# A change to a kernel

A Trainium2 kernel in Tile. Each change is traced through the code before it is run; then its result is given, and at the end why.

## The inputs

From the reference program:

~~~python
D_MODEL = 1024
BATCH = 1
SEQ = 256
DEPTH = 1
CHUNK = 64
M_HEADS = 4
M_HEAD_DIM = D_MODEL // M_HEADS
M_WIDTH = M_HEADS * M_HEAD_DIM
CONV_K = 4
SGU_BLOCK = 128
SGU_GROUPS = 4
SGU_WIDTH = D_MODEL
SGU_GROUP_DIM = SGU_WIDTH // SGU_GROUPS
D_FF = 2816
PROJ_SIZES = (M_WIDTH, M_WIDTH, M_WIDTH, M_WIDTH, M_HEADS, M_HEADS, 2 * SGU_WIDTH, D_MODEL, D_MODEL)
N_PROJ = 4 * M_WIDTH + 2 * M_HEADS + 2 * SGU_WIDTH + 2 * D_MODEL
RMS_EPS = 1e-6
LN_EPS = 1e-5
DEPTH_2 = 2
N_EVEN = (DEPTH_2 + 1) // 2
N_ODD = DEPTH_2 // 2
N_SUB = 3
FFN_RES = 0.5
D_FF_2 = ((8 * D_MODEL // 3 + 127) // 128) * 128
POOL_WINDOWS = (2, 4, 8, 16)
POOL_GROUPS = len(POOL_WINDOWS)
POOL_DIM = D_MODEL // 2
POOL_GROUP_DIM = POOL_DIM // POOL_GROUPS
D_SSM = D_MODEL
SSD_HEADDIM = 64
SSD_HEADS = D_SSM // SSD_HEADDIM
SSD_GROUPS = 2
D_STATE = 128
CONV_DIM = D_SSM + 2 * SSD_GROUPS * D_STATE
SSD_CHUNK = 128
IN_AB = POOL_DIM + D_SSM + CONV_DIM + SSD_HEADS
OUT_AB = POOL_DIM + D_SSM
def setup_inputs(seed=0):
    out = dict(first_inputs(seed))
    for name, value in second_inputs(seed + 1).items():
        if name != "x":
            out[name + "_2"] = value
    return out
def setup_inputs(seed=0):
    import zlib
    import numpy as np
    out = dict(_drawn_inputs(seed))
    spreads = {}
    factors = {'mlstm_conv_b': 8.0,
     'mlstm_b_igate': 8.0,
     'mlstm_head_norm_g': 4.352,
     'sgu_norm_g': 4.095,
     'sgu_norm_b': 8.0,
     'ffn2_norm_g': 3.075,
     'pool_scale_2': 7.122,
     'ssd_conv_b_2': 8.0,
     'ssd_d_2': 8.0,
     'ssd_norm_g_2': 4.354,
     'mla_q_norm_g_2': 8.0,
     'mla_kv_norm_g_2': 8.0}
    for name, (base, spread) in spreads.items():
        noise = np.random.default_rng([zlib.crc32(name.encode()), seed]).standard_normal(out[name].shape)
        drawn = base * np.exp(spread * noise) if base else spread * noise
        out[name] = __import__('jax').numpy.asarray(drawn.astype(out[name].dtype))
    for name, factor in factors.items():
        out[name] = (out[name] * factor).astype(out[name].dtype)
    return out
~~~

## The kernel

This version passes the check below. Parts that the changes do not touch are left out, as marked.

~~~python
from contextlib import ExitStack
import numpy as np
import concourse.bass as bass
import concourse.tile as tile
from concourse import mybir
F32 = mybir.dt.float32
F32R = mybir.dt.float32r
AF = mybir.ActivationFunctionType
ALU = mybir.AluOpType
PSUM = bass.MemoryType.PSUM
P = 128
D = 1024
# ... lines 13 to 28 stand in the diff
    def rows(c):
        return [("rows", wout, idx, k) for k in (2 * c, 2 * c + 1)]
    plan = []
    for c in range(NCH):
        plan += cols(c)
        if 0 < c < NCH - 2:
            plan += rows(c - 1)
    return plan + rows(NCH - 3) + rows(NCH - 2) + rows(NCH - 1)
# ... lines 37 to 41 left out
def _mix_plan():
# ... lines 43 to 53 left out
    return plan + [("rows", "w_mix_out", (0,), k) for k in range(8)]
def _ssd_plan():
    w = "ab_w_in_2"
    plan = _chunk(w, (0,), [(0, 512)])
    for c, tiles in enumerate(((8, 9, 10, 11, 0, 1, 2, 3), (4, 5, 6, 7))):
# ... lines 59 to 61 left out
    return plan + [("rows", "ab_w_out_2", (0,), k) for k in range(12)]
def _mla_plan():
# ... lines 64 to 74 left out
    return plan + [("rows", "mla_w_o_2", (0,), k) for k in range(8)]
STAGES = [
    ("ffn1", _ffn_plan("ffn1_w_in", "ffn1_w_out", (0,))),
# ... lines 78 to 88 left out
def _size(u):
    return D if u[0] == "rows" else u[5] * sum(b - a for a, b in u[3])
def _block(u, arrays):
    w = arrays[u[1]][u[2]]
    if u[0] == "rows":
        return w[u[3] * P:(u[3] + 1) * P]
    k, nk = u[4], u[5]
    rows = w[k * P:(k + nk) * P]
    cols = np.concatenate([rows[:, a:b] for a, b in u[3]], axis=1)
    return cols.reshape(nk, P, -1).transpose(1, 0, 2).reshape(P, -1)
# ... lines 99 to 101 left out
def pack_weights(units, arrays):
    total = sum(_size(u) for u in units) * P
    out = np.empty(total, np.float32)
    off = 0
    for grp in groups(len(units)):
        pair = [units[i] for i in grp]
        n = sum(_size(u) for u in pair)
        view = out[off:off + P * n].reshape(P, n)
# ... lines 110 to 115 left out
def pack_mod(a):
    return np.ascontiguousarray(
        a.reshape(2, D, 9, 8, P).transpose(0, 2, 3, 4, 1)).reshape(144, P, D)
def _pk(v):
    return np.ascontiguousarray(v.reshape(-1, P).T)
def _rep(v):
    return np.ascontiguousarray(np.broadcast_to(v.reshape(1, -1), (P, v.size)))
def _skinny(w):
    return np.ascontiguousarray(w.reshape(8, P, -1).transpose(1, 0, 2)).reshape(P, -1)
VEC = [
    ("g_ffn1", lambda a: _pk(a["ffn1_norm_g"]), 8),
# ... lines 127 to 130 left out
    ("mconv_w", lambda a: np.ascontiguousarray(
        a["mlstm_conv_w"][0].reshape(4, 16, P).transpose(2, 1, 0)).reshape(P, 64), 64),
    ("mconv_b", lambda a: _pk(a["mlstm_conv_b"]), 16),
    ("b_if", lambda a: np.concatenate([_rep(a["mlstm_b_igate"][0]), _rep(a["mlstm_b_fgate"][0])], axis=1), 8),
    ("b_s", lambda a: np.ascontiguousarray(a["sgu_b_s"][0].T), 4),
    ("w_if", lambda a: _skinny(a["w_mix_in"][0][:, MIX_IF:MIX_IF + 8]), 64),
    ("sconv_w", lambda a: np.ascontiguousarray(
        a["ssd_conv_w_2"][0].reshape(4, 12, P).transpose(2, 1, 0)).reshape(P, 48), 48),
# ... lines 139 to 148 left out
VOFF = {}
_o = 0
for _n, _f, _w in VEC:
    VOFF[_n] = (_o, _w)
    _o += _w
NVEC = _o
def pack_vec(a):
    return np.concatenate([f(a) for _, f, _ in VEC], axis=1)
def pack_rows(a):
    return np.stack([a["mlstm_head_norm_g"][0], a["sgu_norm_g"][0], a["sgu_norm_b"][0], a["final_norm_g"],
                     a["final_norm_g_2"], a["c_2"][0]])
def constants():
    ident = np.eye(P, dtype=np.float32)
    tri = np.triu(np.ones((P, P), np.float32))
    neg = np.triu(np.full((P, P), NEG, np.float32), 1)
    inv = (ROPE_THETA ** (-np.arange(0, 32, 2, dtype=np.float64) / 32)).astype(np.float32)
    band = np.zeros((P, 4, 3, P), np.float32)
    s = np.arange(S)[:, None]
    t = np.arange(S)[None, :]
    for g, win in enumerate((2, 4, 8, 16)):
        full = np.where((s <= t) & (s > t - win), 1.0 / np.minimum(t + 1.0, win), 0.0) - (s == t)
# ... lines 170 to 172 left out
    return ident, np.concatenate([tri, neg, _rep(inv)], axis=1), band.reshape(P, -1)
class Builder:
    RAW_BUFS = 3
    MAIN = 6
    LAG = 1
    LAGS = (2, 4, 5, 6)
    SLOTS = ((1, 1, 1, 2, 2),)
    AHEAD = 2
    NB = (7, 0, 6)
    PEND = 2
# ... lines 183 to 188 stand in the diff
    FFN_AT = (3, 2)
    SSD_HELD = 5
    SSD_FAST = 4
    SSD_GRANT = 2
    SSD_AT = {"d3": 4, "dec": 7, "pool": 4, "pool2": 6, "exp": (10, 11), "cb": 6, "mmul": (12, 14), "y1": (12, 19),
              "y2": (15, 20), "y3a": (13, 19), "y3b": (17, 21), "zpost": (18, 23), "ytr": (21, 26), "silu": 1, "xt": 3}
    def __init__(self, ctx, tc, aps, stages):
        self.tc, self.nc, self.ctx, self.aps = tc, tc.nc, ctx, aps
# ... lines 197 to 202 left out
        for gi, grp in enumerate(self.groups):
# ... lines 204 to 209 left out
        self.raws = {}
        self.next_raw = 0
        self.next_split = 0
        self.taken = 0
        self.freed = 0
        self.ready = {}
        self.where = {}
        self.main_free = self.MAIN
# ... lines 218 to 224 left out
        self.clock = 0
# ... lines 226 to 237 left out
        self.pend = None
        self.rstd = [None, None]
    def pool(self, name, bufs, space=None):
# ... lines 241 to 243 left out
    def slot(self, i, shape, dtype, name):
        return self.p_slot.tile(shape, dtype, tag="s%d" % i, name=name)
    def _load_raw(self):
        i = self.next_raw
        o, n = self.offs[i]
        t = self.p_raw.tile([P, 2 * D], F32, tag="raw", name="raw")
        self.nc.sync.dma_start(out=t[:, 0:n], in_=self.aps["wts"][o:o + P * n].rearrange("(p n) -> p n", p=P))
        self.raws[i] = t
        self.next_raw += 1
    def grant(self, slots):
        used = set(self.where.values()) | {w for _, w in self.recycle}
# ... lines 255 to 261 left out
    def _recycle(self, force=False):
        while self.recycle and (force or self.recycle[0][0] <= self.clock):
            w = self.recycle.pop(0)[1]
            if w is None:
                self.main_free += 1
            elif w in self.granted:
                self.extra_free.append(w)
    def _split_one(self):
        u = self.next_split
        gi, base, last = self.group_of[u]
        while self.next_raw <= gi:
            self._load_raw()
        n = _size(self.units[u])
        src = self.raws[gi][:, base:base + n]
        if self.main_free:
            self.main_free -= 1
            self.where[u] = None
            t = self.p_split.tile([P, 2, DP], F32R, tag="sp", name="sp")
        else:
            w = self.extra_free.pop(0)
            self.where[u] = w
            t = self.slot(w, [P, 2, DP], F32R, "sx") if w < 8 else None
        if t is None:
            hi, lo = (self.p_gate.tile([P, D], F32R, tag="gate", name="sg") for _ in range(2))
        else:
            a, b = SHIFT if self.units[u][0] == "cols" and self.units[u][5] == 8 else (0, 0)
            hi, lo = t[:, 0, a:a + D], t[:, 1, b:b + D]
        self.nc.scalar.activation(out=hi[:, 0:n], in_=src, func=AF.Copy)
        self.nc.vector.tensor_tensor(out=lo[:, 0:n], in0=src, in1=hi[:, 0:n], op=ALU.subtract)
        self.ready[u] = (hi, lo)
        self.next_split += 1
        if last:
            del self.raws[gi]
            while self.next_raw < len(self.offs) and len(self.raws) < self.RAW_BUFS:
                self._load_raw()
    def pump(self, most=99):
        while most and self.next_split < len(self.units) and (self.main_free or self.extra_free):
            self._split_one()
            most -= 1
    def take(self):
        u = self.taken
        while self.next_split <= u:
            if not (self.main_free or self.extra_free):
                self._recycle(True)
            self._split_one()
        self.taken += 1
        return self.ready.pop(u)
    def free(self):
        self.recycle.append((self.clock + self.LAG, self.where.pop(self.freed)))
        self.freed += 1
        self.tick()
    def tick(self):
        self.clock += 1
        self._recycle()
        if not self.paused:
            self.pump(1 if self.slow and self.next_split - self.taken >= 5 else 2)
# ... lines 318 to 323 left out
    def after(self, n, f):
        self.todo.append((self.clock + n, self.seq, f))
        self.seq += 1
    def run_due(self, force=False):
        while True:
            due = sorted(x for x in self.todo if force or x[0] <= self.clock)
# ... lines 330 to 333 left out
    def _mod_load(self):
        t = self.p_mraw.tile([P, D], F32, tag="mraw", name="mraw")
        self.nc.sync.dma_start(out=t, in_=self.aps["mod"][self.mod_next_raw])
# ... lines 337 to 341 left out
    def mod_one(self):
# ... lines 343 to 351 left out
        src = self.mod_raw.pop(i)
        acc = self.mod_acc
        nc.vector.scalar_tensor_tensor(out=src, in0=src, scalar=1.0, in1=self.c_act, op0=ALU.mult, op1=ALU.mult,
# ... lines 355 to 360 left out
    def mod_finish(self, seg, acc):
# ... lines 362 to 365 left out
        if part % 3 == 2:
# ... lines 367 to 371 left out
            self.after(4, fin)
# ... lines 373 to 377 left out
    def mod_bcast(self, seg, v):
        nc = self.nc
        g = self.p_gate.tile([P, D], F32, tag="gate", name="gate")
        for h in range(2):
            ps = self.tp()
            for j in range(4):
                k = 4 * h + j
                nc.tensor.transpose(ps[:, j * P:(j + 1) * P], v[:, k:k + 1].to_broadcast([P, P]), self.ident)
            nc.scalar.activation(out=g[:, h * 512:(h + 1) * 512], in_=ps, func=AF.Copy,
                                 scale=(1.0 if seg % 9 == 5 else 0.5))
        self.mod_gate[seg] = g
    def mod_need(self, seg):
        while self.mod_piece < (seg + 1) * 8:
# ... lines 391 to 396 stand in the diff
    def mm(self):
        return self.p_ps.tile([P, 512], F32, tag="mm", name="mm")
    def tp(self):
        return self.p_ps.tile([P, 512], F32, tag="tp", name="tp")
    def scr(self, name="scr"):
        return self.p_xn.tile([P, D], F32, tag="xn", name=name)
    def small(self, n, name="sm"):
        return self.p_small.tile([P, n], F32, tag="sm%d" % n, name=name)
    def rsqrt(self, src, n=1):
        out = self.small(n, "rs")
        self.nc.gpsimd.tensor_tensor(out=out, in0=src, in1=self.mhalf[:, 0:n], op=ALU.pow)
        return out
    def row_bc(self, i, out):
        self.nc.sync.dma_start(out=out, in_=self.aps["rows"][i].partition_broadcast(P))
    def row_gate(self, i):
        t = self.p_gate.tile([P, D], F32, tag="gate", name="row")
        self.row_bc(i, t)
        return t
    def mm3(self, out, ah, al, bh, bl, first, last):
        nc = self.nc
        nc.tensor.matmul(out, ah, bh, start=first, stop=False)
        nc.tensor.matmul(out, ah, bl, start=False, stop=False)
        nc.tensor.matmul(out, al, bh, start=False, stop=last)
    def setup(self):
        nc = self.nc
        self.p_const = self.pool("const", 1)
        self.p_misc = self.pool("misc", 1)
        self.p_raw = self.pool("rawp", self.RAW_BUFS)
        self.p_split = self.pool("split", self.MAIN)
        self.p_slot = self.pool("slot", 1)
        self.p_xT = self.pool("xT", 1)
        self.p_x = self.pool("x", 1)
        self.p_xn = self.pool("xn", 2)
        self.p_mraw = self.pool("mrawp", 3)
        self.p_gate = self.pool("gate", 3)
        self.p_vec = self.pool("mvec", 8)
# ... lines 433 to 464 stand in the diff
        nc = self.nc
        ss = self.small(2, "ss")
        for h in range(2):
            sl = slice(h * 512, (h + 1) * 512)
            nc.scalar.activation(out=junk[:, sl], in_=src[:, sl], func=AF.Square, scale=1.0 / 32.0,
                                 accum_out=ss[:, h:h + 1])
        ms = self.small(1, "ms")
        nc.vector.scalar_tensor_tensor(out=ms, in0=ss[:, 0:1], scalar=RMS_EPS, in1=ss[:, 1:2], op0=ALU.add,
                                       op1=ALU.add)
        return ms, ss
    def scaled(self, out, src, r):
        for h in range(2):
            sl = slice(h * 512, (h + 1) * 512)
            self.nc.vector.tensor_scalar(out=out[:, sl], in0=src[:, sl], scalar1=r, scalar2=None, op0=ALU.mult)
    def norm_a(self, t, nx, halves=(0, 1)):
        nc = self.nc
        x, fg = self.x[t], nx["end"]
        if nx["fold"]:
            return x
        if 0 in halves:
            self.stat = self.scr("xn"), self.small(2, "ss"), self.small(2, "sg")
        xn, ss, sg = self.stat
        for h in halves:
            sl = slice(h * 512, (h + 1) * 512)
            nc.scalar.activation(out=xn[:, sl], in_=x[:, sl], func=AF.Square, scale=1.0 / 32.0,
                                 accum_out=ss[:, h:h + 1])
            if fg is not None:
                nc.vector.tensor_tensor(out=x[:, sl], in0=x[:, sl], in1=fg[:, sl], op=ALU.mult)
                nc.scalar.activation(out=xn[:, sl], in_=x[:, sl], func=AF.Square, scale=1.0 / 32.0,
                                     accum_out=sg[:, h:h + 1])
        if 1 not in halves:
            return None
        ms = self.small(1, "ms")
        nc.vector.scalar_tensor_tensor(out=ms, in0=ss[:, 0:1], scalar=RMS_EPS, in1=ss[:, 1:2], op0=ALU.add,
                                       op1=ALU.add)
        if fg is None:
            self.scaled(xn, x, self.rsqrt(ms))
            return xn
        m2 = self.small(1, "m2")
        nc.vector.tensor_tensor(out=m2, in0=sg[:, 0:1], in1=sg[:, 1:2], op=ALU.add)
        nc.vector.scalar_tensor_tensor(out=m2, in0=ms, scalar=RMS_EPS, in1=m2, op0=ALU.mult, op1=ALU.add)
        r2 = self.rsqrt(m2)
        r = self.rsqrt(ms)
# ... lines 508 to 514 stand in the diff
        banks = []
        for b in range(2):
            ps = self.tp().rearrange("p (k t) -> p k t", k=4)
            for j in range(4):
                k = 4 * b + j
                nc.tensor.transpose(ps[:, j, :], src[:, k * P:(k + 1) * P], self.ident)
# ... lines 521 to 531 stand in the diff
                                            op=ALU.mult)
                nc.scalar.activation(out=vb[1][:, j], in_=banks[1][:, j], func=AF.Copy, scale=g[:, 4 + j:5 + j])
            else:
                nc.vector.tensor_scalar(out=vb[0][:, j], in0=banks[0][:, j], scalar1=g[:, j:j + 1],
                                        scalar2=sh[:, j:j + 1], op0=ALU.mult, op1=ALU.add)
                nc.scalar.activation(out=vb[1][:, j], in_=banks[1][:, j], func=AF.Identity, scale=g[:, 4 + j:5 + j],
                                     bias=sh[:, 4 + j:5 + j])
        for b in range(2):
# ... lines 540 to 547 stand in the diff
            nc.gpsimd.tensor_tensor(out=r, in0=ms, in1=self.mhalf[:, 0:1], op=ALU.pow)
            self.rstd[t] = r
    def new_xT(self):
        self.xh = self.p_xT.tile([P, 8, S], F32R, tag="xh", name="xh")
        self.xl = self.p_xT.tile([P, 8, S], F32R, tag="xl", name="xl")
    def residual(self, t, accs, gate, halves=(0, 1)):
        nc = self.nc
        x = self.x[t]
        for h in halves:
            sl = slice(h * 512, (h + 1) * 512)
            if isinstance(gate, float):
                nc.vector.scalar_tensor_tensor(out=x[:, sl], in0=accs[h], scalar=gate, in1=x[:, sl], op0=ALU.mult,
                                               op1=ALU.add)
            else:
                nc.vector.tensor_tensor(out=accs[h], in0=accs[h], in1=gate[:, sl], op=ALU.mult)
                nc.vector.tensor_tensor(out=x[:, sl], in0=accs[h], in1=x[:, sl], op=ALU.add)
    def mod_start(self):
        self.row_bc(5, self.c_act)
        for i in range(3):
# ... lines 567 to 581 stand in the diff
            hi, lo = units[i]
            ah, al = lhs(k, t)
            for h in range(2):
                sl = slice(h * 512, (h + 1) * 512)
                nc.tensor.matmul(accs[t][h], ah, hi[:, sl], start=(k == 0), stop=False)
                nc.tensor.matmul(accs[t][h], ah, lo[:, sl], start=False, stop=False)
                if k == last:
                    nc.tensor.matmul(accs[t][h], al, hi[:, sl], start=False, stop=True)
            if k != last:
                for h in range(2):
                    sl = slice(h * 512, (h + 1) * 512)
                    nc.tensor.matmul(accs[t][h], al, hi[:, sl], start=False, stop=False)
            if release:
                self.free()
            if hooks and i in hooks:
                hooks[i]()
    def out_unit(self, lhs, accs, k, last):
        u = self.take()
        self.out_pass([u], lhs, accs, 0, [k], last, False)
        self.out_pass([u], lhs, accs, 1, [k], last, True)
    def finish(self, lhs, accs, ks, last, gate, nxt, hooks=None, units=None):
        gate = gate()
        nx = nxt()
        n = len(ks)
        if units is None:
            units = [self.take() for _ in ks]
            self.out_pass(units, lhs, accs, 0, ks, last, False, hooks)
        if nx is not None:
            self.residual(0, accs[0], gate)
        else:
            self.last_tile(0, [(0, 512, accs[0][0], None), (512, D, accs[0][1], None)], gate)
            rest = self.tp()[:, 0:256]
            def project(a, b, acc, first):
                for u, k in zip(units, ks):
                    ah, al = lhs(k, 1)
                    self.mm3(acc, ah, al, u[0][:, a:b], u[1][:, a:b], first and k == ks[0], k == last)
            self.last_tile(1, [(0, 512, accs[1][0], lambda acc: project(0, 512, acc, False)),
                               (512, D, accs[1][1], lambda acc: project(512, 768, acc[:, 0:256], False)),
                               (768, D, rest, lambda acc: project(768, D, acc, True))], gate)
            return
        s0 = self.norm_a(0, nx)
# ... lines 623 to 630 left out
        hook(self.NB[1] if nx["fold"] else self.NB[2] if nx["end"] is not None else self.NB[0],
             lambda: self.norm_b(0, s0, nx))
        hook(h0, lambda: (self.residual(1, accs[1], gate, (0,)), self.norm_a(1, nx, (0,))))
# ... lines 634 to 637 left out
        s1 = self.norm_a(1, nx, (1,))
        self.pend = lambda: self.norm_b(1, s1, nx)
        self.slow = True
    def out_half_pass(self, units, lhs, acc, t, ks, last, early, hooks):
        order = [(i, h) for i in range(early) for h in range(2)]
        order += [(i, h) for h in range(2) for i in range(early, len(ks))]
        for step, (i, h) in enumerate(order):
            hi, lo = units[i]
            ah, al = lhs(ks[i], t)
            sl = slice(h * 512, (h + 1) * 512)
            self.mm3(acc[h], ah, al, hi[:, sl], lo[:, sl], ks[i] == 0, ks[i] == last)
            if h:
                self.free()
            for f in hooks.get(step, ()):
                f()
    def last_tile(self, t, pieces, gate):
        nc = self.nc
        x, xn = self.x[t], self.scr("xn")
        n = len(pieces)
        ss = self.small(n, "sl")
        for i, (a, b, acc, run) in enumerate(pieces):
            if run is not None:
                run(acc)
            sl = slice(a, b)
            nc.vector.tensor_tensor(out=acc, in0=acc, in1=gate[:, sl], op=ALU.mult)
            nc.vector.tensor_tensor(out=x[:, sl], in0=acc, in1=x[:, sl], op=ALU.add)
            if i < n - 1:
                sl = slice(a, min(b, pieces[i + 1][0]))
            nc.scalar.activation(out=xn[:, sl], in_=x[:, sl], func=AF.Square, scale=1.0 / 32.0,
# ... lines 667 to 669 left out
            if i == n - 1:
                ms = self.small(1, "ms")
                nc.vector.scalar_tensor_tensor(out=ms, in0=ss[:, i - 1:i], scalar=RMS_EPS, in1=ss[:, i:i + 1],
                                               op0=ALU.add, op1=ALU.add)
                r = self.rsqrt(ms)
            nc.vector.tensor_tensor(out=x[:, sl], in0=x[:, sl], in1=self.fg[:, sl], op=ALU.mult)
        m = 640
        out = self.aps["out"][t * P:(t + 1) * P]
        nc.vector.tensor_scalar(out=xn[:, 0:m], in0=x[:, 0:m], scalar1=r, scalar2=None, op0=ALU.mult)
        nc.scalar.activation(out=xn[:, m:D], in_=x[:, m:D], func=AF.Copy, scale=r)
        nc.sync.dma_start(out=out[:, 0:m], in_=xn[:, 0:m])
        nc.scalar.dma_start(out=out[:, m:D], in_=xn[:, m:D])
    def in_chunk(self, outs, nk, n, lhs, first=False, then=None):
        nu = nk // 2
        units = [None] * nu
        def part(o, units, t, i, m):
            hi, lo = units[i]
            for j in range(2):
                k = 2 * i + j
                ah, al = lhs(k, t)
                self.mm3(o[t][:, 0:m], ah, al, hi[:, j * m:(j + 1) * m], lo[:, j * m:(j + 1) * m], k == 0,
                         k == nk - 1)
        if first:
            p, self.pend = self.pend, None
            units = [self.take() for _ in range(nu)]
# ... lines 695 to 701 left out
            if then is not None and self.clock:
                for i in range(max(0, min(self.AHEAD, nu - 1, self.next_split - self.taken))):
                    self.ahead.append(self.take())
                    part(then[0], self.ahead, 0, i, then[1])
            for i in range(nu):
                part(outs, units, 1, i, n)
                self.free()
# ... lines 709 to 712 left out
        for i in range(nu):
            if i >= n_ahead:
                units[i] = self.take()
                part(outs, units, 0, i, n)
            part(outs, units, 1, i, n)
            self.free()
    def x_lhs(self, k, t):
        sl = slice(t * P, (t + 1) * P)
# ... lines 721 to 726 stand in the diff
        accs = [[None, None], [None, None]]
        row = [None]
        def hT(c):
            return hbuf[c % 2][:, (c // 2) % 2]
        def post(c, outs):
            for t in range(2):
                sg = buf[:, t]
                h = buf[:, 2 + 2 * (c % 3) + t]
                if fold:
                    nc.scalar.activation(out=sg, in_=outs[t][:, 0:256], func=AF.Silu, scale=self.rstd[t])
                    nc.vector.scalar_tensor_tensor(out=h, in0=outs[t][:, 256:512], scalar=self.rstd[t], in1=sg,
# ... lines 738 to 741 left out
        def trans(c):
            dst = hT(c)
            for t in range(2):
                h = buf[:, 2 + 2 * (c % 3) + t]
                ps = self.tp()[:, 0:256].rearrange("p (k t) -> p k t", k=2)
                for j in range(2):
                    nc.tensor.transpose(ps[:, j, :], h[:, j * P:(j + 1) * P], self.ident)
                hi, lo = (dst[:, i, :, t * P:(t + 1) * P] for i in range(2))
                nc.scalar.activation(out=hi, in_=ps, func=AF.Copy)
# ... lines 751 to 770 stand in the diff
            g, u = (o.rearrange("p (m t) -> p m t", m=2) for o in outs)
            if fold:
                r = row[0].unsqueeze(1).to_broadcast([P, 2, S])
                nc.vector.tensor_tensor(out=sg, in0=g, in1=r, op=ALU.mult)
                nc.scalar.activation(out=sg, in_=sg, func=AF.Silu)
                nc.vector.tensor_tensor(out=h, in0=u, in1=r, op=ALU.mult)
                nc.vector.tensor_tensor(out=h, in0=h, in1=sg, op=ALU.mult)
            else:
                nc.scalar.activation(out=sg, in_=g, func=AF.Silu)
                nc.vector.tensor_tensor(out=h, in0=u, in1=sg, op=ALU.mult)
        def chan_split(c):
            h, dst = buf[:, 2 + 2 * (c % 3):4 + 2 * (c % 3)], hT(c)
            nc.scalar.activation(out=dst[:, 0], in_=h, func=AF.Copy)
            nc.vector.tensor_tensor(out=dst[:, 1], in0=h, in1=dst[:, 0], op=ALU.subtract)
        def lhs(k, t):
            d = hT(k // 2)
            sl = slice(t * P, (t + 1) * P)
# ... lines 788 to 806 stand in the diff
            if c == 1:
                units = [self.take(), self.take()]
                self.out_pass(units, lhs, accs, 0, [0, 1], last, False)
                self.out_pass(units, lhs, accs, 1, [0, 1], last, True)
            elif 0 < c < NCH - 2:
# ... lines 812 to 818 stand in the diff
            if c == NCH - 3:
                self.mod_rate = 0.0
        self.revoke()
        self.finish(lhs, accs, list(range(last - 5, last + 1)), last, gate, nxt, {0: lambda: chan_split(NCH - 1)})
    def conv_a(self, ps, tmp, w, b):
        nc = self.nc
        nc.scalar.activation(out=tmp, in_=ps, func=AF.Identity, scale=w[:, 3:4], bias=b)
# ... lines 826 to 828 left out
    def m_tile(self):
        hi, lo = self.take()
        ps = self.mm()[:, 0:S]
        for k in range(8):
            sl = slice(k * P, (k + 1) * P)
            self.mm3(ps, hi[:, sl], lo[:, sl], self.xh[:, k, :], self.xl[:, k, :], k == 0, k == 7)
        return ps
    def skinny(self, name, n):
        nc = self.nc
        w = self.p_misc.tile([P, 2, 128], F32R, tag="skw", name="skw")[:, :, 0:8 * n]
        nc.scalar.activation(out=w[:, 0], in_=self.v(name), func=AF.Copy)
        nc.vector.tensor_tensor(out=w[:, 1], in0=self.v(name), in1=w[:, 0], op=ALU.subtract)
        buf = self.p_misc.tile([16, S], F32, tag="skT", name="skT")[0:n]
        def project():
            ps = self.tp()[0:n, 0:S]
            for k in range(8):
                sl = slice(k * n, (k + 1) * n)
                self.mm3(ps, w[:, 0, sl], w[:, 1, sl], self.xh[:, k], self.xl[:, k], k == 0, k == 7)
            nc.scalar.activation(out=buf, in_=ps, func=AF.Copy)
        def turn():
            ps = self.tp()
# ... lines 850 to 864 left out
    def misc(self, shape, name):
        return self.p_misc.tile(shape, F32, tag=name, name=name)
    def mix(self, gate, nxt, fold):
# ... lines 868 to 870 left out
        qT = self.slot(0, [P, 8, S], F32, "qT")
        kT = self.slot(1, [P, 8, S], F32, "kT")
        vx = self.slot(2, [P, 2112], F32, "vx")[:, 0:2056].rearrange("p (t h d) -> p t h d", t=2, h=4)
        tok = self.misc([P, 16], "tok")
# ... lines 875 to 879 left out
        def g1():
            ps = if_run()
            nc.vector.tensor_tensor(out=ifs, in0=ps.rearrange("p (t c) -> p t c", t=2),
                                    in1=self.v("b_if").unsqueeze(1).to_broadcast([P, 2, 8]), op=ALU.add)
# ... lines 884 to 886 left out
            nc.scalar.activation(out=y, in_=y, func=AF.Exp, scale=-1.0)
            self.log1p(y, w, p)
            nc.vector.scalar_tensor_tensor(out=f, in0=f, scalar=0.0, in1=p, op0=ALU.min, op1=ALU.subtract)
        def g2():
            gw = st["gw"] = self.slot(4, [4, 6, S], F32, "gw")
            ps = self.tp()
# ... lines 893 to 899 left out
            nc.vector.tensor_tensor(out=gw[:, 3], in0=ps[0:4, 0:S], in1=gw[:, 2], op=ALU.subtract)
# ... lines 901 to 903 left out
        def g3():
            gw = st["gw"]
            ps = self.tp()
# ... lines 907 to 909 left out
            nc.vector.tensor_copy(out=tok, in_=ps[:, 0:16])
        def g4(h):
            E = st["E"]
            ps = self.tp()
            nc.tensor.matmul(ps[:, 0:S], self.ident[0:4, h:h + 1].to_broadcast([4, P]), st["gw"][:, 4], start=True,
# ... lines 915 to 985 left out
        for h in range(4):
# ... lines 987 to 995 left out
            if h == 0:
                rows = st["rows"] = self.slot(7, [P, 2, D], F32, "rows")
# ... lines 998 to 1004 left out
        rows = st["rows"]
# ... lines 1006 to 1023 left out
        def s1(t):
# ... lines 1025 to 1098 left out
    def ssd(self, gate, nxt, fold):
# ... lines 1100 to 1202 left out
        outs = [self.mm(), self.mm()]
# ... lines 1204 to 1227 left out
        T = self.SSD_AT
# ... lines 1229 to 1263 left out
        def ytr(g, t):
# ... lines 1265 to 1273 left out
            hi, lo = (yT[g][:, i, :, t * P:(t + 1) * P] for i in range(2))
# ... lines 1275 to 1280 left out
        for g, tiles in enumerate(((8, 9, 10, 11, 0, 1, 2, 3), (4, 5, 6, 7))):
# ... lines 1282 to 1291 left out
        def lhs(k, t):
            src, j = (yp, k) if k < 4 else (yT[(k - 4) // 4], (k - 4) % 4)
            sl = slice(t * P, (t + 1) * P)
            return src[:, 0, j, sl], src[:, 1, j, sl]
        held = self.SSD_HELD
# ... lines 1297 to 1305 left out
    def rope_tables(self, wait=0):
# ... lines 1307 to 1309 left out
        pos_i = self.pos_i
        pos = self.misc([P, 2], "pos")
# ... lines 1312 to 1322 left out
        for _ in range(5):
# ... lines 1324 to 1335 left out
        self.after(wait, last) if wait else last()
# ... lines 1337 to 1348 left out
    def mla(self, gate, nxt, fold):
        nc = self.nc
        scale = 1.0 / float(np.sqrt(96.0))
# ... lines 1352 to 1360 left out
        def q_split(c, t):
# ... lines 1362 to 1368 left out
            hi, lo = (a[:, 3 * c:3 * c + 3, t * P:(t + 1) * P] for a in qkvT)
            nc.scalar.activation(out=hi, in_=v, func=AF.Copy)
            nc.vector.tensor_tensor(out=lo, in0=v, in1=hi, op=ALU.subtract)
        def kv_split():
# ... lines 1373 to 1380 left out
            hi, lo = (a[:, 6:8] for a in qkvT)
            nc.scalar.activation(out=hi, in_=v, func=AF.Copy)
            nc.vector.tensor_tensor(out=lo, in0=v, in1=hi, op=ALU.subtract)
        def q_rstd():
            for t in range(2):
                ms = self.small(1, "ms")
# ... lines 1387 to 1394 left out
        for c in range(3):
# ... lines 1396 to 1413 left out
            for t in range(2):
# ... lines 1415 to 1419 left out
                else:
                    nc.scalar.activation(out=qa[t][:, 768:1024], in_=outs[t][:, 0:256], func=AF.Copy)
                    nc.scalar.activation(out=tmp[:, t, 0:256], in_=outs[t][:, 0:256], func=AF.Square,
                                         scale=1.0 / 16.0, accum_out=ssk[t])
# ... lines 1424 to 1435 left out
        def ukv(which, half):
            outs = [self.mm(), self.mm()]
            self.in_chunk(outs, 2, 512, sub_lhs(kvT))
            for t in range(2):
                dst = kx[t] if which == 0 else vx[:, t]
                nc.scalar.activation(out=dst[:, 8 * half:8 * half + 8, 0:64],
                                     in_=outs[t].rearrange("p (h d) -> p h d", d=64), func=AF.Copy,
                                     scale=rkv[:, t:t + 1])
        def uq_nope(half):
            outs = [self.mm(), self.mm()]
            self.in_chunk(outs, 6, 512, sub_lhs(qaT))
            for t in range(2):
                nc.scalar.activation(out=qx[t][:, 8 * half:8 * half + 8, 0:64],
                                     in_=outs[t].rearrange("p (h d) -> p h d", d=64), func=AF.Copy,
                                     scale=rq[:, t:t + 1])
# ... lines 1451 to 1506 left out
        def st_g(j):
# ... lines 1508 to 1512 left out
            nc.scalar.activation(out=d[:, 0], in_=ps[:, 0:S], func=AF.Copy)
            nc.vector.tensor_tensor(out=d[:, 1], in0=ps[:, 0:S], in1=d[:, 0], op=ALU.subtract)
        lb, ld, le, lg = self.LAGS
        total = 16 + lg
        def slot(i):
            if 0 <= i - lg < 16 and (i - lg) % 2 == 1:
                st_g((i - lg) // 2)
            if 0 <= i - le < 16:
                st_e(i - le)
            if 0 <= i - ld < 16:
                st_d(i - ld)
            if 0 <= i - lb < 16:
                st_b(i - lb)
            if i < 16:
                st_a(i)
        nslot = [0]
        def slots(n):
            for _ in range(n):
                if nslot[0] < total:
                    slot(nslot[0])
                    nslot[0] += 1
        self.mod_rate = self.mod_left / 16.0
        outs = [self.mm(), self.mm()]
# ... lines 1536 to 1542 left out
        work += [self.scr("att"), self.scr("att")]
        oT.append(self.slot(0, [P, 2, 4, S], F32R, "oT0"))
        for i, n in enumerate(self.SLOTS[0]):
            self.after(1 + i, lambda n=n: slots(n))
# ... lines 1547 to 1549 left out
        oT.append(self.slot(1, [P, 2, 4, S], F32R, "oT1"))
        accs = [[self.mm(), self.mm()], [self.mm(), self.mm()]]
        score_ps += accs[1]
        self.mod_rate = 0.0
        def o_lhs(k, t):
            sl = slice(t * P, (t + 1) * P)
# ... lines 1556 to 1558 left out
        for k in range(8):
            slots(max(0, 2 * k + 2 + lg + (1 if k < 7 else 0) - nslot[0]))
            if k == 0:
                self.pump()
                self.revoke()
            units.append(self.take())
            if k == self.MLA_PRE[0]:
                self.grant((3, 4, 5, 6, 7))
                self.pump(self.MLA_PRE[1])
# ... lines 1568 to 1571 left out
def program(tc, aps, stages):
# ... lines 1573 to 1575 left out
    with tc.manual_schedule(), ctx:
        b = Builder(ctx, tc, aps, stages)
# ... lines 1578 to 1580 left out
        def entry(i):
# ... lines 1582 to 1585 left out
            if name not in seg0:
                return {"g": b.v("g_" + name), "sh": None, "end": None, "fold": name != "mix"}
# ... lines 1588 to 1590 left out
            return {"g": b.mod_vec.pop(seg + 1), "sh": b.mod_vec.pop(seg), "end": end, "fold": False}
# ... lines 1592 to 1597 left out
        if aps.get("mod") is not None:
# ... lines 1599 to 1601 left out
            else:
                b.after(b.MOD_START, b.mod_start)
        b.begin(entry(0))
        for i, name in enumerate(names):
            b.mod_left += MOD_PIECES[name] if aps.get("mod") is not None else -1000
            b.mod_rate = 0.0
            run = {"mix": b.mix, "ssd": b.ssd, "mla": b.mla}.get(name, b.ffn)
            if name == "ffnA1":
# ... lines 1610 to 1621 stand in the diff
        "cst": np.concatenate([ident, pack_vec(a), cst], axis=1),
        "sgu": np.ascontiguousarray(a["sgu_w_s"][0].transpose(2, 0, 1)),
        "pool": np.concatenate([band, np.ascontiguousarray(a["pool_w_2"][0].transpose(1, 0, 2)).reshape(P, -1)],
                               axis=1),
        "pos": np.ascontiguousarray(a["positions_2"].reshape(2, P).T),
    }
def kernel(**inputs):
    import concourse.bacc as bacc
    from concourse.bass_utils import run_bass_kernel_spmd
    a = {k: np.asarray(v) for k, v in inputs.items()}
    packed = host_arrays(a, STAGES)
    nc = bacc.Bacc("TRN2", target_bir_lowering=False, num_devices=1, dynamic_dma_scratch_size=2048)
    arrays, aps = {}, {}
    for name in INS:
        arr = packed[name]
        arrays["in_" + name] = arr
        aps[name] = nc.dram_tensor("in_" + name, arr.shape, mybir.dt.from_np(arr.dtype), kind="ExternalInput").ap()
    aps["out"] = nc.dram_tensor("out_0", (S, D), F32, kind="ExternalOutput").ap()
    with tile.TileContext(nc) as tc:
        program(tc, aps, STAGES)
    r = run_bass_kernel_spmd(nc, [arrays], core_ids=[0])
    return r.results[0]["out_0"].reshape(1, S, D)
~~~

## The check

Each version is built for the chip and then run in the instruction-level simulator with its race detector on. The run must end, and the outputs must be finite and agree with the reference within bounds. A version can fail by a data race, a semaphore race, a deadlock, NaN or inf, wrong values, a read of memory that it has not written, or a refusal by the build. The simulator fills memory that was never written with NaN and refuses most reads of bytes that still belong to an earlier tile. Tile gives a tile its slot at its first write; tiles of one tag take their slots in the order in which the code first writes them, while other ready work may be reordered; a deadlock over slots is found when the kernel is built.

## Change 1, to the kernel above

~~~diff
--- before.py
+++ after.py
@@ -13,16 +13,17 @@
 S = 256
 FF = 2816
 NCH = FF // 256
-TOK_CHUNKS = 2
 RMS_EPS = 1e-6
 LN_EPS = 1e-5
 ROPE_THETA = 10000.0
 NEG = -1.0e30
 DP = D + 64
 SHIFT = (16, 48)
+def tok_chunks(win):
+    return 0 if win == "ffn1_w_in" else 2
 def _ffn_plan(win, wout, idx):
     def cols(c):
-        if c >= TOK_CHUNKS:
+        if c >= tok_chunks(win):
             return [u for o in (0, FF) for m in range(2) for u in _mtile(win, idx, o + c * 256 + m * 128)]
         return [("cols", win, idx, [(c * 256, c * 256 + 256), (FF + c * 256, FF + c * 256 + 256)], k, 2)
                 for k in range(0, 8, 2)]
@@ -183,6 +184,7 @@
     PEND_MLA = 3
     MLA_PRE = (6, 1)
     TAIL = 5
+    WARM = (9, 2, 1, 1)
     MOD_START = 8
     MIX_AT = {"g": (2, 4, 7), "g4": 6, "g5": 10, "silu": 2, "hs": (6, 5), "hn": (11, 8), "s1": (1, 2), "s2": (6, 8),
               "merge": (2, 2)}
@@ -391,6 +393,9 @@
             self.mod_left -= 1
             self.mod_one()
         self.mod_flush()
+    def v_of(self, t, name):
+        o, w = VOFF[name]
+        return t[:, P + o:P + o + w]
     def v(self, name, i=0, n=None):
         o, w = VOFF[name]
         return self.vec[:, o + i:o + i + (w if n is None else n)]
@@ -433,32 +438,42 @@
         self.p_small = self.pool("small", 8)
         self.p_ps = self.pool("ps", 4, PSUM)
         self.x = [self.p_x.tile([P, D], F32, tag="x%d" % t, name="x%d" % t) for t in range(2)]
-        for h in range(2):
-            sl = slice(h * 512, (h + 1) * 512)
-            nc.sync.dma_start(out=self.x[0][:, sl], in_=self.aps["x"][0:P, sl])
+        self.xin = self.slot(7, [P, 8, S], F32, "xin")
         cst = self.p_const.tile([P, NVEC + 3 * P + 16], F32, name="cst")
-        lead = P + 32
-        nc.scalar.dma_start(out=cst[:, 0:lead], in_=self.aps["cst"][:, 0:lead])
-        self._load_raw()
+        g = self.v_of(cst, "g_ffn1")
+        nc.scalar.dma_start(out=g, in_=self.v_of(self.aps["cst"], "g_ffn1"))
+        raw = self.p_raw.tile([P, 2 * D], F32, tag="raw", name="raw")
+        self.raws[0] = raw
+        self.next_raw = 1
+        w0 = self.aps["wts"][0:P * D].rearrange("(p n) -> p n", p=P)
+        xT = self.aps["xT"].rearrange("p (k t) -> p k t", k=8)
+        for i in range(4):
+            sl = slice(i * S, (i + 1) * S)
+            nc.sync.dma_start(out=self.xin[:, 2 * i:2 * i + 2], in_=xT[:, 2 * i:2 * i + 2])
+            nc.scalar.dma_start(out=raw[:, sl], in_=w0[:, sl])
         self.ident = cst[:, 0:P]
         self.vec = cst[:, P:P + NVEC]
         self.tri = cst[:, P + NVEC:2 * P + NVEC]
         self.neg = cst[:, 2 * P + NVEC:3 * P + NVEC]
         self.inv = cst[:, 3 * P + NVEC:3 * P + NVEC + 16]
+        self.ones = self.p_const.tile([P, P], F32, name="ones")
+        nc.vector.memset(self.ones, 1.0)
         self.warm = self.p_const.tile([P, 1], F32, name="warm")
         nc.vector.memset(self.warm, 0.0)
         self.preload(AF.Silu)
+        self.warm_ps = self.mm()
+        self.spin(self.WARM[0])
         self._load_raw()
         self._load_raw()
-        nc.sync.dma_start(out=self.x[1], in_=self.aps["x"][P:2 * P, :])
-        nc.sync.dma_start(out=cst[:, lead:], in_=self.aps["cst"][:, lead:])
+        nc.sync.dma_start(out=self.x[0], in_=self.aps["x"][0:P, :])
+        self.cst = cst
         self.pos_i = self.p_const.tile([P, 2], mybir.dt.int32, name="pos_i")
-        nc.sync.dma_start(out=self.pos_i, in_=self.aps["pos"])
-        self.ones = self.p_const.tile([P, P], F32, name="ones")
-        nc.vector.memset(self.ones, 1.0)
         self.mhalf = self.p_const.tile([P, 8], F32, name="mhalf")
         nc.vector.memset(self.mhalf, -0.5)
         self.c_act = self.p_const.tile([P, D], F32, name="c_act")
+    def spin(self, n):
+        for _ in range(n):
+            self.nc.tensor.matmul(self.warm_ps[:, 0:P], self.ones, self.ones, start=True, stop=True)
     def preload(self, func):
         self.nc.scalar.activation(out=self.warm, in_=self.warm, func=func)
     def sumsq(self, t, junk, src):
@@ -508,7 +523,7 @@
         self.scaled(xn, x, r2)
         self.scaled(x, x, r)
         return xn
-    def norm_b(self, t, src, nx, start=False):
+    def norm_b(self, t, src, nx):
         nc = self.nc
         g, sh = nx["g"], nx["sh"]
         tsl = slice(t * P, (t + 1) * P)
@@ -521,11 +536,7 @@
             banks.append(ps)
         vs = self.scr("v") if nx["fold"] else src
         vb = [vs[:, b * 512:(b + 1) * 512].rearrange("p (k t) -> p k t", k=4) for b in range(2)]
-        if start:
-            for b in range(2):
-                nc.vector.tensor_tensor(out=vb[b], in0=banks[b],
-                                        in1=g[:, 4 * b:4 * b + 4].unsqueeze(2).to_broadcast([P, 4, P]), op=ALU.mult)
-        for j in range(0 if start else 4):
+        for j in range(4):
             if sh is None:
                 if j == 0:
                     nc.vector.tensor_tensor(out=vb[0], in0=banks[0], in1=g[:, 0:4].unsqueeze(2).to_broadcast([P, 4, P]),
@@ -540,8 +551,6 @@
             hi, lo = self.xh[:, 4 * b:4 * b + 4, tsl], self.xl[:, 4 * b:4 * b + 4, tsl]
             nc.scalar.activation(out=hi, in_=vb[b], func=AF.Copy)
             nc.vector.tensor_tensor(out=lo, in0=vb[b], in1=hi, op=ALU.subtract)
-            if start:
-                self.pump(1)
         if nx["fold"]:
             ms, _ = self.sumsq(t, self.scr("sq"), self.x[t])
             r = self.p_misc.tile([P, 1], F32, tag="rstd%d" % t, name="rstd")
@@ -567,15 +576,40 @@
             self.after(2 + 2 * i, self._mod_load)
         self.after(3, lambda: self.nc.scalar.activation(out=self.c_act, in_=self.c_act, func=AF.Silu))
     def begin(self, nx):
+        nc = self.nc
+        g = nx["g"]
         self.new_xT()
-        s0 = self.norm_a(0, nx)
-        if nx["fold"]:
-            self.norm_b(0, s0, nx, True)
-        else:
-            self.norm_b(0, s0, nx)
-            self.pump(2)
-        s1 = self.norm_a(1, nx)
-        self.pend = lambda: self.norm_b(1, s1, nx)
+        self.main_free -= 1
+        self.where[0] = None
+        t = self.p_split.tile([P, 2, DP], F32R, tag="sp", name="sp")
+        hi, lo = (t[:, i, o:o + D] for i, o in enumerate(SHIFT))
+        src = self.raws[0]
+        for i in range(4):
+            sl = slice(i * S, (i + 1) * S)
+            for k in (2 * i, 2 * i + 1):
+                nc.scalar.activation(out=self.xh[:, k], in_=self.xin[:, k], func=AF.Copy, scale=g[:, k:k + 1])
+                nc.vector.scalar_tensor_tensor(out=self.xl[:, k], in0=self.xin[:, k], scalar=g[:, k:k + 1],
+                                               in1=self.xh[:, k], op0=ALU.mult, op1=ALU.subtract)
+            nc.scalar.activation(out=hi[:, sl], in_=src[:, sl], func=AF.Copy)
+            nc.vector.tensor_tensor(out=lo[:, sl], in0=src[:, sl], in1=hi[:, sl], op=ALU.subtract)
+        self.ready[0] = (hi, lo)
+        self.next_split = 1
+        del self.raws[0]
+        self._load_raw()
+        nc.sync.dma_start(out=self.x[1], in_=self.aps["x"][P:2 * P, :])
+        o, w = VOFF["g_ffn1"]
+        for sl in (slice(0, P + o), slice(P + o + w, NVEC + 3 * P + 16)):
+            nc.sync.dma_start(out=self.cst[:, sl], in_=self.aps["cst"][:, sl])
+        nc.sync.dma_start(out=self.pos_i, in_=self.aps["pos"])
+        def stat(t):
+            ms, _ = self.sumsq(t, self.scr("sq"), self.x[t])
+            r = self.p_misc.tile([P, 1], F32, tag="rstd%d" % t, name="rstd")
+            nc.gpsimd.tensor_tensor(out=r, in0=ms, in1=self.mhalf[:, 0:1], op=ALU.pow)
+            self.rstd[t] = r
+        self.pump(2)
+        stat(0)
+        self.pump(1)
+        stat(1)
     def out_pass(self, units, lhs, accs, t, ks, last, release, hooks=None):
         nc = self.nc
         for i, k in enumerate(ks):
@@ -721,6 +755,7 @@
         return self.xh[:, k, sl], self.xl[:, k, sl]
     def ffn(self, gate, nxt, fold):
         nc = self.nc
+        tok = 0 if self.clock == 0 else 2
         buf = self.slot(0, [P, 8, 256], F32, "hbuf")
         hbuf = [self.slot(i, [P, 2, 2, 2, S], F32R, "hT%d" % i) for i in (1, 2)]
         self.grant((3, 4, 5, 6, 7))
@@ -751,20 +786,21 @@
                 nc.vector.tensor_tensor(out=lo, in0=ps, in1=hi, op=ALU.subtract)
         def scale_row():
             row[0] = self.p_misc.tile([P, S], F32, tag="skw", name="rrow")
-            ps = self.tp()
+            ps = self.tp() if tok else self.mm()
             for t in range(2):
                 nc.tensor.transpose(ps[:, t * P:(t + 1) * P], self.rstd[t].to_broadcast([P, P]), self.ident)
             nc.scalar.activation(out=row[0], in_=ps[:, 0:S], func=AF.Copy)
         def chan_chunk(c):
             outs = [self.tp(), self.tp()]
-            for o in outs:
-                for m in range(2):
-                    hi, lo = self.take()
-                    for k in range(8):
-                        sl = slice(k * P, (k + 1) * P)
-                        self.mm3(o[:, m * S:(m + 1) * S], hi[:, sl], lo[:, sl], self.xh[:, k], self.xl[:, k], k == 0,
-                                 k == 7)
-                    self.free()
+            for n in range(4):
+                o = outs[n // 2][:, n % 2 * S:(n % 2 + 1) * S]
+                hi, lo = self.take()
+                for k in range(8):
+                    sl = slice(k * P, (k + 1) * P)
+                    self.mm3(o, hi[:, sl], lo[:, sl], self.xh[:, k], self.xl[:, k], k == 0, k == 7)
+                    if c == n == tok and k in (1, 3, 5):
+                        self.spin(self.WARM[(k + 1) // 2])
+                self.free()
             return outs
         def chan_post(c, outs):
             sg, h = (buf[:, i:i + 2] for i in (0, 2 + 2 * (c % 3)))
@@ -788,19 +824,21 @@
             return d[:, 0, k % 2, sl], d[:, 1, k % 2, sl]
         last = 2 * NCH - 1
         for c in range(NCH):
-            if c == 0:
+            if c == 0 and tok:
                 outs, outs1 = [self.tp(), self.tp()], [self.mm(), self.mm()]
                 self.in_chunk(outs, 8, 512, self.x_lhs, True, (outs1, 512))
-            elif c < TOK_CHUNKS:
+            elif c < tok:
                 outs = outs1
                 self.in_chunk(outs, 8, 512, self.x_lhs)
             else:
                 outs = chan_chunk(c)
-            if c < TOK_CHUNKS:
+            if c == 0 and not tok:
+                self.after(2, lambda outs=outs: (scale_row(), chan_post(0, outs)))
+            elif c < tok:
                 post(c, outs)
             else:
                 chan_post(c, outs)
-            if c == 0 and fold:
+            if c == 0 and fold and tok:
                 self.after(2, scale_row)
             if c == 1:
                 accs = [[self.mm(), self.mm()], [self.mm(), self.mm()]]
@@ -812,7 +850,7 @@
                 for k in (2 * c - 2, 2 * c - 1):
                     self.out_unit(lhs, accs, k, last)
             if c < NCH - 1:
-                self.after(self.FFN_AT[c > 0], lambda c=c: (trans if c < TOK_CHUNKS else chan_split)(c))
+                self.after(self.FFN_AT[c > 0], lambda c=c: (trans if c < tok else chan_split)(c))
             self.slow = c < 1
             if c == (3 if self.clock < 40 else 1):
                 self.mod_rate = self.mod_left / (48.0 - 6.0 * c)
@@ -1610,12 +1648,13 @@
                 b.after(16, lambda: b.rope_tables(3))
             run(lambda i=i: gate(i), lambda i=i: entry(i + 1), name in ("ffn1", "ffn2"))
             b.run_due(True)
-INS = ["x", "wts", "mod", "rows", "cst", "sgu", "pool", "pos"]
+INS = ["x", "xT", "wts", "mod", "rows", "cst", "sgu", "pool", "pos"]
 def host_arrays(a, stages):
     ident, cst, band = constants()
     units = [u for s in stages for u in s[1]]
     return {
         "x": np.ascontiguousarray(a["x"][0]),
+        "xT": np.ascontiguousarray(a["x"][0].T.reshape(8, P, S).transpose(1, 0, 2)).reshape(P, -1),
         "wts": pack_weights(units, a),
         "mod": pack_mod(a["mod_w_2"]),
         "rows": pack_rows(a),
~~~

### Trace

1. The diff, hunk by hunk.
 - `tok_chunks(win)`: the column units of ffn1 all become `_mtile` units; other FFNs keep two token chunks.
 - `WARM = (9, 2, 1, 1)`: spin counts.
 - `v_of`: columns of a named vector within cst.
 - `setup`: slot tag s7 as `xin`; a g_ffn1 DMA; raw 0 loaded by hand in four pieces; `ones` moved up; `warm_ps` from PSUM tag mm; nine spins.
 - `norm_b`: the `start` branch goes.
 - `begin`: xh/xl from xin, unit 0 split by hand, rest of cst, x[1], pos, row statistics.
 - `ffn`: `tok`, `scale_row` on mm, `chan_chunk` as one loop with spins, dispatch on `tok`.
 - `host_arrays`: new input `xT`.

2. Does the first weight block match its load? `_size` of a unit with nk = 8 and 128 columns is 8*128 = 1024 = D, and `w0` covers P*D values as [128, 1024], cut into four pieces of 256. The group layout is in omitted lines; `del self.raws[0]` after one unit requires group 0 to hold one unit, which the printed lines do not contradict. `hi, lo` use `SHIFT` = 16 and 48 within DP = 1088: 48 + 1024 = 1072 fits, and it matches `_split_one` for nk = 8.

3. Who writes the bytes `begin` reads? g is `b.v("g_ffn1")`, that is cst columns P+o to P+o+8, written by the early scalar-queue DMA through `v_of`. The two later cst DMAs write 0 to P+o and P+o+w to the end, so g is neither rewritten nor left out. xin is [128, 8, 256]; four DMAs write planes 2i and 2i+1, and piece i reads the same planes. On the host, `x.T.reshape(8, P, S).transpose(1, 0, 2)` places x[t, k*128+p] at [p, k, t], which is the layout of xh. The normal order of RMS scaling stays legal because `rstd` multiplies later. Bytes and layout agree.

4. Is raw reused too early? Tag raw has three buffers: raw 0, then two `_load_raw` calls. `begin` deletes raws[0] and loads raw 3, whose DMA waits for the ACT and DVE reads of raw 0 that precede it in code. Those reads need only DMAs issued earlier. Nothing circular.

5. Slot s7: xin is 8*256*4 = 8192 bytes, below the 2*1088*4 = 8704 bytes of an `sx` tile under the same tag. `grant((3, 4, 5, 6, 7))` lets a split use s7 later; its first write waits for the last read of xin in `begin`, already issued. Closed.

6. `stat(t)` reads x[t] (DMAs queued earlier in code) and mhalf (memset in `setup`), with fresh `sq`, `ss`, `ms`. The pow on gpsimd touches SBUF only. ident, needed by `scale_row`, arrives with the first cst piece. These are ordered by data dependencies.

7. ffn1 by hand, tok = 0 since clock is 0. Chunk 0 takes four units into two tp tiles; each `free` ticks, so clock is 4 afterwards. `after(2, ...)` puts `scale_row` and `chan_post(0)` at clock 6, and chan_split(0) at 7. Chunk 1 runs clocks 4 to 8, so row[0] exists before `chan_post(1)`, and the split of chunk 0 exists before the first `out_pass`. tp holds two tiles for chunk 0 and two for chunk 1, and `scale_row` takes mm rather than a fifth tp. Timing holds.

8. Spins in ffn1: each is a fp32 matmul of `ones` by `ones` into `self.warm_ps[:, 0:P]`, 512 bytes in its own bank. `start=True` clears written-bits of that bank only, per the PSUM page of the Trainium skill, so the open group in `outs` is not disturbed. The operands are legal, and `ones` is memset before.

9. How long does `warm_ps` live? It is `self.mm()`, one tile under tag mm of `self.pool("ps", 4, PSUM)`. Tags mm and tp with four bufs of one bank each fill all eight banks. The condition in `chan_chunk` is `if c == n == tok and k in (1, 3, 5)`. For ffn1 tok = 0, so it is true at c = 0, n = 0 only: spins of 2, 1, 1. Is it false in the later FFNs?

10. In a later FFN clock is above 0 and `tok` = 2. Chunks 0 and 1 go through `in_chunk`; chunk 2 calls `chan_chunk(2)`, and n runs 0, 1, 2, 3. At n = 2 the chain reads 2 == 2 == 2, which is true. So spins run there too at k = 1, 3, 5, writing the same `self.warm_ps` object. The run line names "ffn1" and "ffn2", and "ffnA1" appears as a stage name, so such FFNs exist. `self.warm_ps` is assigned only once in the printed lines, in `setup`.

11. Consequence for slots. A tile's release depends on all its accessors, so `warm_ps` keeps its mm slot from the nine spins in `setup` until the last FFN's chunk 2. Three mm slots remain. At c = 1 of ffn1, `accs = [[self.mm(), self.mm()], [self.mm(), self.mm()]]` asks for four tiles. `out_pass` on units k = 0 and 1 writes accs[0] for both halves, then accs[1] for both halves. All four stay open until the pass `finish` closes them at k = 21.

12. Count at that point: mm tile 1 is `warm_ps`, tile 2 the `scale_row` tile (released after its ACT copy), tiles 3 to 6 the accumulators. Live: `warm_ps` and four accumulators, five against four. The first write of accs[1][1] waits for a slot. accs[0][0], accs[0][1] and accs[1][0] are freed only after later matmuls of ffn1, which follow in program order behind the blocked matmul. `warm_ps` is freed only after the spins of a later FFN, which need ffn1's output first. Is another order possible? The kernel runs inside `tc.manual_schedule()`, which makes each engine issue its instructions in the order written, and the later spins are written behind ffn1's matmuls, so none can be moved ahead. The cycle closes.

13. Remaining place: `v_of` on `aps["cst"]` is a plain column slice, and INS gains "xT" which `host_arrays` supplies as [128, 2048]. No fault.

14. Weighing. The input path, the splits and the timing of chunk 0 agree with the code. The chained comparison fires again with tok = 2, stretching the warm-up tile over the whole program and leaving three banks for four accumulators. It is certain on every schedule and independent of data. The forecast is a deadlock over the mm slots, found when the kernel is built.

Verdict before the run: it deadlocks (chance of passing: 6 in 100).

### Result

The version deadlocked.

~~~text
DeadlockException: Deadlock detected!
Tile sp_487 (needed by I-488, InstActivation from kernel.py::291) is waiting for a slot of tag 'sp' (without tag= or offset=, a tile's tag is its name) of pool 'split' (bufs=6); all of that tag's slots are held by sp_295, sp_327, sp_361, sp_388, sp_426, sp_455.
Tile mm_468 (needed by I-483, InstMatmult from kernel.py::620) is waiting for a slot of tag 'mm' (without tag= or offset=, a tile's tag is its name) of pool 'ps' (bufs=4); all of that tag's slots are held by mm_115, mm_465, mm_466, mm_467.
Tile raw_499 (needed by I-500, InstDMACopy from kernel.py::252) is waiting for a slot of tag 'raw' (without tag= or offset=, a tile's tag is its name) of pool 'rawp' (bufs=3); all of that tag's slots are held by raw_333, raw_391, raw_458.
If the tiles on a line above must be live at the same time, raise bufs= for their tag or give some of them another tag.
  line 1679, in kernel: with tile.TileContext(nc) as tc:
~~~

## Trying a fix

Steps 10 to 12 found it: `c == n == tok` holds again at 2, so `mm_115` is `warm_ps`, `mm_465` to `mm_467` are three accumulators, and `mm_468` finds none of 4 bufs. The spins must be confined to chunk 0 of the first FFN.

~~~diff
--- before.py
+++ after.py
@@ -799,5 +799,5 @@
                     sl = slice(k * P, (k + 1) * P)
                     self.mm3(o, hi[:, sl], lo[:, sl], self.xh[:, k], self.xl[:, k], k == 0, k == 7)
-                    if c == n == tok and k in (1, 3, 5):
+                    if c == n == tok == 0 and k in (1, 3, 5):
                         self.spin(self.WARM[(k + 1) // 2])
                 self.free()
~~~

With `tok == 0` required, the last access to `warm_ps` is the spin at k = 5 of ffn1's first unit. Its slot is then free before the four accumulators are first written, and `scale_row` frees its own after one copy. The waits for `sp` and `raw` should follow from the blocked matmul and go with it. The patch adds no tile. What remains is wrong values or a race in the new input path, which the deadlock would have hidden; the printed layouts agree, so that risk is small. Chance of passing: 88 in 100.

The patched version passed the check.

The pass confirms that the later spins held the slot and that the waits on `sp` and `raw` went with it; the patched version was not run on a chip. The patch cures the fault. It keeps the nine spins of `setup` and those of ffn1's first unit, and gives up only the spins in chunk 2 of the later FFNs.

## Why change 1 failed

The rule, from the code and Tile's release by all accessors, is that a tile keeps its slot until its last accessor has run; here that accessor stands behind the blocked matmul in program order, however little it reads. Before the change `setup` took no `mm` tile, so nothing taken there could still hold a slot when ffn1's accumulators were due.

On a chip. The build stops while the instructions are being ordered, so no program exists and nothing reaches a chip.

The trace in hindsight. Steps 9 to 12 decided it: the second firing of the chained comparison, then five live tiles against four slots.

Step 12 is false in "the spins of a later FFN, which need ffn1's output first": `spin` reads only `self.ones`. It is their place behind ffn1's matmuls in program order that holds them back.

Step 2 rested on the left-out `groups` and `_mtile`, and step 10 on the left-out lines of `STAGES` for the later FFNs. The patched version's pass settles, for the check, the doubts of steps 2 to 7 on loads, layouts and timing. No second fault showed.

To carry over. When a change adds accesses to a long-lived tile of a shared tag, run their guard through every later call of the shared function: a condition such as `c == n == tok` can hold again for another `tok` and keep the slot while other tiles of the tag are due.
